# A change to a kernel

A Trainium2 kernel in Tile for eight cores. Each change is traced through the code before it is run; then its result is given, and at the end why.

## The inputs

From the reference program:

~~~python
D_MODEL = 1024
BATCH = 1
SEQ = 256
DEPTH = 1
DEC_BATCH = 1
DEC_SEQ = 256
PAST_LEN = 128
N_META = 16
GRID_W = 64
CONV_WIDTH = 512
CONV_GROUPS = 8
CONV_KERNEL = 3
N_HEADS = 8
N_KV_HEADS = 2
Q_PER_KV = N_HEADS // N_KV_HEADS
HEAD_DIM = 64
AXIS_DIM = HEAD_DIM // 2
ROPE_THETA = 10000.0
Q_BLOCK = 128
ATTN_WIDTH = N_HEADS * HEAD_DIM
KV_WIDTH = N_KV_HEADS * HEAD_DIM
MIX_WIDTH = CONV_WIDTH + ATTN_WIDTH
IN_WIDTH = 3 * CONV_WIDTH + ATTN_WIDTH + 2 * KV_WIDTH
IN_SPLITS = [CONV_WIDTH, 2 * CONV_WIDTH, 3 * CONV_WIDTH,
             3 * CONV_WIDTH + ATTN_WIDTH, 3 * CONV_WIDTH + ATTN_WIDTH + KV_WIDTH]
PEER_HEADS = 8
PEER_NKEYS = 128
PEER_EXPERTS = PEER_NKEYS * PEER_NKEYS
PEER_QDIM = 256
PEER_HALF = PEER_QDIM // 2
PEER_TOPK = 16
PEER_CHUNK = 256
EPS = 1e-6
kernel_name = 'hymba_conv_gqa_peer_encoder'
_drawn_inputs = setup_float32
def setup_float32(seed: int = 0) -> dict:
    key = jax.random.key(0)
    ks = jax.random.split(key, 16)
    nrm = jax.random.normal
    f32 = jnp.float32
    return {
        'x_prompt': nrm(ks[0], (BATCH, SEQ, D_MODEL), f32),
        'x_sample': nrm(ks[1], (DEC_BATCH, DEC_SEQ, D_MODEL), f32),
        'meta_tokens': nrm(ks[2], (N_META, D_MODEL), f32),
        'norm_mix_g': 1.0 + 0.05 * nrm(ks[3], (DEPTH, D_MODEL), f32),
        'w_in': nrm(ks[4], (DEPTH, D_MODEL, IN_WIDTH), f32) * D_MODEL ** -0.5,
        'conv_w': nrm(ks[5], (DEPTH, CONV_KERNEL, CONV_WIDTH), f32) * CONV_KERNEL ** -0.5,
        'q_norm_g': 1.0 + 0.05 * nrm(ks[6], (DEPTH, HEAD_DIM), f32),
        'k_norm_g': 1.0 + 0.05 * nrm(ks[7], (DEPTH, HEAD_DIM), f32),
        'conv_out_g': 1.0 + 0.05 * nrm(ks[8], (DEPTH, CONV_WIDTH), f32),
        'attn_out_g': 1.0 + 0.05 * nrm(ks[9], (DEPTH, ATTN_WIDTH), f32),
        'w_out': nrm(ks[10], (DEPTH, MIX_WIDTH, D_MODEL), f32) * MIX_WIDTH ** -0.5,
        'norm_ffn_g': 1.0 + 0.05 * nrm(ks[11], (DEPTH, D_MODEL), f32),
        'peer_wq': nrm(ks[12], (DEPTH, D_MODEL, PEER_HEADS * PEER_QDIM), f32) * D_MODEL ** -0.5,
        'peer_subkeys': nrm(ks[13], (DEPTH, PEER_HEADS, 2, PEER_NKEYS, PEER_HALF), f32) * PEER_HALF ** -0.5,
        'peer_u': nrm(ks[14], (DEPTH, PEER_EXPERTS, D_MODEL), f32) * D_MODEL ** -0.5,
        'peer_v': nrm(ks[15], (DEPTH, PEER_EXPERTS, D_MODEL), f32) * 0.25,
    }
def setup_float32(seed=0):
    import zlib
    import numpy as np
    out = dict(_drawn_inputs(seed))
    spreads = {}
    factors = {}
    for name, (base, spread) in spreads.items():
        noise = np.random.default_rng([zlib.crc32(name.encode()), seed]).standard_normal(out[name].shape)
        drawn = base * np.exp(spread * noise) if base else spread * noise
        out[name] = __import__('jax').numpy.asarray(drawn.astype(out[name].dtype))
    for name, factor in factors.items():
        out[name] = (out[name] * factor).astype(out[name].dtype)
    return out
def setup_inputs():
    return {k: jnp.asarray(v).astype(jnp.bfloat16) for k, v in setup_float32(0).items()}
~~~

## The kernel

This version passes the check below. Parts that the changes do not touch are left out, as marked.

~~~python
import math
import numpy as np
import ml_dtypes
import concourse.bass as bass
import concourse.tile as tile
from concourse import mybir
from concourse.kernels.custom_comms.mesh import (
    tile_mesh_allgather_device,
    tile_mesh_alltoall_device,
    tile_mesh_reducescatter_device,
)
AF = mybir.ActivationFunctionType
OP = mybir.AluOpType
AX = mybir.AxisListType
BF = mybir.dt.bfloat16
F32 = mybir.dt.float32
EPS = 1e-6
ALL = ("core_a", "core_b", "hbm")
GROUPS = [list(range(8))]
def input_shard_spec():
    return {
        "conv_w": (None, None, ALL),
        "conv_out_g": (None, ALL),
        "attn_out_g": (None, ALL),
        "w_out": (None, None, ALL),
        "norm_ffn_g": (None, ALL),
        "peer_wq": (None, None, ALL),
        "peer_subkeys": (None, ALL, None, None, None),
        "peer_u": (None, ALL, None),
        "peer_v": (None, ALL, None),
    }
# ... lines 32 to 44 stand in the diff
    t = np.arange(256)
    ang = np.zeros((64, 256))
# ... lines 47 to 61 stand in the diff
    ident_np, consts_np = _tables()
    ident_d = nc.inline_tensor(ident_np, name="ident_table")
    consts_d = nc.inline_tensor(consts_np, name="mix_consts")
    pid = nc.sync.partition_id()
    x_in = [ins["x_prompt"], ins["x_sample"]]
    w_in = ins["w_in"]
    pools = []
    def open_pool(cm):
        p = cm.__enter__()
        pools.append(cm)
        return p
    sb = open_pool(tc.sbuf_pool(name="sb", bufs=1))
    pre_cm = tc.sbuf_pool(name="pre", bufs=1)
    pre = pre_cm.__enter__()
    pst_cm = tc.sbuf_pool(name="prestream", bufs=2)
    pst = pst_cm.__enter__()
    ident = sb.tile([128, 128], BF, name="ident")
    nc.sync.dma_start(out=ident[:], in_=ident_d[:, :])
    ident = ident[:]
    gin = pre.tile([128, 8], BF, name="gin")
    nc.gpsimd.dma_start(out=gin[:], in_=ins["norm_mix_g"][0, :].rearrange("(k p) -> p k", p=128), allow_slow_non_contiguous=True)
    xraw = pre.tile([128, 4, 1024], BF, name="xraw")
    for i in range(4):
        s, h = divmod(i, 2)
        nc.sync.dma_start(out=xraw[:, i, :], in_=x_in[s][0, h * 128 : (h + 1) * 128, :])
    xmeta = pre.tile([16, 1024], BF, name="xmeta")
    nc.gpsimd.dma_start(out=xmeta[:], in_=ins["meta_tokens"][:, :])
    wsb = pre.tile([128, 8, 3, 2, 64], BF, name="wsb")
    wv = w_in[0].rearrange("(k p) n -> p k n", p=128)
    kvi = pid // 4
    starts = [[512 + pid * 64, 1536 + pid * 64], [1024 + pid * 64, 2048 + kvi * 64], [pid * 64, 2176 + kvi * 64]]
# ... lines 93 to 120 stand in the diff
    nc.sync.dma_start(out=wout[64:128], in_=wo[1])
    xs = pre.tile([128, 4, 128], BF, name="xs")
    for s in range(2):
        nc.sync.dma_start(
# ... lines 125 to 207 stand in the diff
    sq = pre.tile([128, 2, 528], BF, name="sq")
# ... lines 209 to 364 stand in the diff
    po_ = open_pool(tc.sbuf_pool(name="post", bufs=1, reuse_waits="tile"))
    st = open_pool(tc.sbuf_pool(name="poststream", bufs=2, reuse_waits="tile"))
    rt = open_pool(tc.sbuf_pool(name="route", bufs=4, reuse_waits="tile"))
# ... lines 368 to 379 stand in the diff
    Hs = po_.tile([128, 16, 512], BF, name="Hs")
    Gi = [po_.tile([128, 8, 256], BF, name=f"Gi{tt}") for tt in range(4)]
    Ss, JRs, last_exp = [], [], []
    def norms(s):
        c2 = slice(2 * s, 2 * s + 2)
# ... lines 385 to 392 stand in the diff
        psl = pw_.tile([128, 256], F32, tag="w", name="psl")
# ... lines 394 to 406 stand in the diff
            nc.vector.tensor_tensor(
                xn[:, 2 * g : 2 * g + 2, cs],
                hall[:, s, 2 * g : 2 * g + 2, 0:256],
                hrb[:, cs].unsqueeze(1).broadcast_to([128, 2, 256]),
                op=OP.mult,
            )
    def route(tt):
        S = Ss[tt]
        A = rt.tile([128, 2, 16], F32, name="A")
        S2 = rt.tile([128, 2, 128], F32, name="Sx")
        for p in range(2):
            nc.vector.max(out=A[:, p, 0:8], in_=S[:, p, :])
        for p in range(2):
            nc.vector.match_replace(out=S2[:, p, :], in_to_replace=A[:, p, 0:8], in_values=S[:, p, :], imm_value=-3.0e38)
        for p in range(2):
            nc.vector.max(out=A[:, p, 8:16], in_=S2[:, p, :])
        nA = rt.tile([128, 2], F32, name="nA")
        nc.vector.tensor_scalar(out=nA[:], in0=A[:, :, 0], scalar1=-1.0, scalar2=None, op0=OP.mult)
        Ex = rt.tile([128, 2, 128], BF, name="Ex")
        W = rt.tile([128, 2, 4], F32, name="W")
        for p in range(2):
            nc.scalar.activation(Ex[:, p, :], S[:, p, :], AF.Exp, bias=nA[:, p : p + 1])
            nc.scalar.activation(W[:, p, :], A[:, p, 0:4], AF.Exp, bias=nA[:, p : p + 1])
        C = rt.tile([128, 100], F32, name="C")
        nc.vector.tensor_tensor(
            C[:, 0:64].rearrange("p (r k) -> p r k", r=4),
            A[:, 0, 0:4].unsqueeze(2).broadcast_to([128, 4, 16]),
            A[:, 1, :].unsqueeze(1).broadcast_to([128, 4, 16]),
            op=OP.add,
        )
        nc.vector.tensor_tensor(
            C[:, 64:100].rearrange("p (k r) -> p k r", k=3),
            A[:, 1, 0:3].unsqueeze(2).broadcast_to([128, 3, 12]),
            A[:, 0, 4:16].unsqueeze(1).broadcast_to([128, 3, 12]),
            op=OP.add,
        )
        T = rt.tile([128, 16], F32, name="T")
        C2 = rt.tile([128, 100], F32, name="C2")
        nc.vector.max(out=T[:, 0:8], in_=C[:])
        nc.vector.match_replace(out=C2[:], in_to_replace=T[:, 0:8], in_values=C[:], imm_value=-3.0e38)
        nc.vector.max(out=T[:, 8:16], in_=C2[:])
        nT = rt.tile([128, 1], F32, name="nT")
        nc.vector.tensor_scalar(out=nT[:], in0=T[:, 0:1], scalar1=-1.0, scalar2=None, op0=OP.mult)
        Zt = rt.tile([128, 16], F32, name="Zt")
        Z = rt.tile([128, 1], F32, name="Z")
        last_exp.append(nc.scalar.activation(Zt[:], T[:], AF.Exp, bias=nT[:], accum_out=Z[:]))
        mx = rt.tile([128, 1], F32, name="mx")
        nc.vector.tensor_reduce(out=mx[:], in_=A[:].rearrange("p a k -> p (a k)"), axis=AX.X, op=OP.max, apply_absolute_value=True)
        th = rt.tile([128, 1], F32, name="th")
        nc.vector.scalar_tensor_tensor(out=th[:], in0=mx[:], scalar=-float(2.0**-21), in1=T[:, 15:16], op0=OP.mult, op1=OP.add)
        tau = rt.tile([128, 2, 4], F32, name="tau")
        nc.vector.tensor_scalar(out=tau[:], in0=A[:, :, 0:4], scalar1=th[:], scalar2=-1.0, op0=OP.subtract, op1=OP.mult)
        E1x = rt.tile([128, 128], BF, name="E1x")
        nc.vector.scalar_tensor_tensor(out=E1x[:], in0=S[:, 0, :], scalar=A[:, 0, 3:4], in1=Ex[:, 0, :], op0=OP.is_lt, op1=OP.mult)
        nc.vector.reciprocal(Z[:], Z[:])
        Wz = rt.tile([128, 2, 4], F32, name="Wz")
        nc.vector.tensor_scalar(out=Wz[:], in0=W[:], scalar1=Z[:], scalar2=None, op0=OP.mult)
        JI = rt.tile([128, NROW, 2, 128], BF, name="JI")
        for r in range(4):
            eng = nc.gpsimd if r < 3 else nc.vector
            eng.tensor_scalar(out=JI[:, r, 1, :], in0=S[:, 0, :], scalar1=A[:, 0, r : r + 1], scalar2=Wz[:, 0, r : r + 1], op0=OP.is_equal, op1=OP.mult)
        for r in range(3):
            eng = nc.gpsimd if r < 2 else nc.vector
            eng.tensor_scalar(out=JI[:, 4 + r, 0, :], in0=S[:, 1, :], scalar1=A[:, 1, r : r + 1], scalar2=Wz[:, 1, r : r + 1], op0=OP.is_equal, op1=OP.mult)
        for r in range(4):
            nc.vector.scalar_tensor_tensor(out=JI[:, r, 0, :], in0=S[:, 1, :], scalar=tau[:, 0, r : r + 1], in1=Ex[:, 1, :], op0=OP.is_ge, op1=OP.mult)
        for r in range(3):
            nc.vector.scalar_tensor_tensor(out=JI[:, 4 + r, 1, :], in0=S[:, 0, :], scalar=tau[:, 1, r : r + 1], in1=E1x[:], op0=OP.is_ge, op1=OP.mult)
        JR = st.tile([8 * NROW, 16, 256], BF, name="JR")
        tile_mesh_alltoall_device(
            tc, JR[:], JI[:].rearrange("p r a n -> p r (a n)"), "R (S t) r c -> S (R r) t c", replica_groups=GROUPS, stream=f"ji{tt % 2}"
        )
        JRs.append(JR)
    def gates(tt):
        JR = JRs[tt]
        Gs = st.tile([128, 128, 16], BF, name="Gs")
        for q in range(4):
            pgt = pg.tile([128, 4, 128], F32, name="pgt")
            for l in range(4):
                t = q * 4 + l
                nc.tensor.matmul(pgt[:, l, :], lhsT=JR[:, t, 0:128], rhs=JR[:, t, 128:256], start=True, stop=True)
            dst = Gs[:, :, q * 4 : (q + 1) * 4]
            src = pgt[:].rearrange("p t i -> p i t")
            if q % 2 == 0:
                nc.vector.tensor_copy(dst, src)
            else:
                nc.scalar.copy(dst, src)
        tile_mesh_alltoall_device(
            tc, Gi[tt][:], Gs[:].rearrange("p (s i) t -> p s (i t)", s=8), "R p S f -> S p R f", replica_groups=GROUPS, stream=f"g{tt % 2}"
        )
    NRAW = 8
    def expert(e):
# ... lines 499 to 501 left out
        if e < NRAW:
            nc.scalar.copy(Hs[:, e, :], pt[:])
        else:
            g = nc.scalar.activation(Hs[:, e, :], pt[:], AF.Gelu)
            dep(g, last_exp[-1], NOSYNC, "act table order")
    def value(tt):
        ts_ = slice(tt * 128, (tt + 1) * 128)
        a = st.tile([128, 16, 8, 16], BF, name="a")
        nc.vector.tensor_tensor(
            a[:], Hs[:, :, ts_].rearrange("p e (r t) -> p e r t", r=8), Gi[tt][:].rearrange("p r (e t) -> p e r t", e=16), op=OP.mult
        )
        part = st.tile([128, 1024], BF, name="part")
        for hh in range(2):
# ... lines 515 to 519 left out
            nc.scalar.copy(part[:, hh * 512 : (hh + 1) * 512], pvt[:])
        red = st.tile([128, 128], BF, name="red")
        tile_mesh_reducescatter_device(tc, red[:], part[:], "R t (S d) -> S t d", replica_groups=GROUPS)
        nc.vector.tensor_tensor(red[:], red[:], hres[:, tt, :], op=OP.add)
        fin = st.tile([128, 8, 128], BF, name="fin")
        tile_mesh_allgather_device(tc, fin[:], red[:], "R t d -> S t R d", replica_groups=GROUPS, stream="fin")
        s, h = divmod(tt, 2)
        nc.sync.dma_start(out=outs[s][0, h * 128 : (h + 1) * 128, :], in_=fin[:].rearrange("p r d -> p (r d)"))
    with tc.manual_schedule(engines={mybir.EngineType.PE}):
# ... lines 529 to 536 left out
        vview = ins["peer_v"][0].rearrange("(e p) d -> p e d", p=128)
        for q in range(8):
            d = nc.sync.dma_start(out=vsb[:, q * 2 : (q + 1) * 2, :], in_=vview[:, q * 2 : (q + 1) * 2, :])
            dep(d, red, SYNC, "after the exchange of h")
        for tt in range(4):
            route(tt)
# ... lines 543 to 547 left out
        for e in range(0, NRAW, 2):
            g = nc.scalar.activation(Hs[:, e : e + 2, :], Hs[:, e : e + 2, :], AF.Gelu)
            dep(g, last_exp[-1], NOSYNC, "act table order")
        value(0)
        gates(3)
        for tt in range(1, 4):
            value(tt)
    for cm in reversed(pools):
        cm.__exit__(None, None, None)
~~~

## The check

Each version is built for the chip and then run in the instruction-level simulator with its race detector on. The run must end, and the outputs must be finite and agree with the reference within bounds. A version can fail by a data race, a semaphore race, a deadlock, NaN or inf, wrong values, a read of memory that it has not written, or a refusal by the build. The simulator fills memory that was never written with NaN and refuses most reads of bytes that still belong to an earlier tile. Tile gives a tile its slot at its first write; tiles of one tag take their slots in the order in which the code first writes them, while other ready work may be reordered; a deadlock over slots is found when the kernel is built. The race detector takes semaphore waits and drains, with what follows from them, as order. Queue order serves between TensorE's matmuls and transposes, except in the row-tile case below; on another engine it does not order a compute instruction's write after an earlier compute instruction's read, whatever the distance. It also counts as data races, when nothing orders them, two engines on one PSUM bank and 32-partition quadrant, reads included; two matmuls from different row tiles of one tiling mode into one bank and quadrant; and two Pool instructions in which different Q7 cores both read or both write the same 16 partitions, the cores being counted from each operand's start partition. A wait on an engine's compute instruction covers its earlier compute instructions. Most reads of SBUF or PSUM bytes last written under another tensor's name are refused, padding included.

## Change 1, to the kernel above

~~~diff
--- before.py
+++ after.py
@@ -32,13 +32,10 @@
 def _tables():
     bf = ml_dtypes.bfloat16
     ident = np.eye(128, dtype=np.float32)
-    blk = np.zeros((128, 128), np.float32)
-    blk[:64, :64] = 1.0
-    blk[64:, 64:] = 1.0
-    rot = np.zeros((128, 128), np.float32)
+    rot = np.zeros((64, 64), np.float32)
     for b in range(2):
         for i in range(16):
-            m = 64 + b * 32 + i
+            m = b * 32 + i
             rot[m + 16, m] = -1.0
             rot[m, m + 16] = 1.0
     freqs = 10000.0 ** (-np.arange(0, 32, 2, dtype=np.float64) / 32)
@@ -47,15 +44,7 @@
     for i in range(16):
         ang[i] = ang[i + 16] = (t // 64) * freqs[i]
         ang[32 + i] = ang[48 + i] = (t % 64) * freqs[i]
-    cos = np.ones((128, 528), np.float32)
-    sin = np.zeros((128, 528), np.float32)
-    for s in range(2):
-        cos[64:, s * 256 : (s + 1) * 256] = np.cos(ang)
-        sin[64:, s * 256 : (s + 1) * 256] = np.sin(ang)
-    blka = np.zeros((128, 128), np.float32)
-    blka[:64, 64:] = EPS
-    blka[64:, 64:] = 1.0
-    consts = np.concatenate([blk, blka, rot, cos, sin], axis=1).astype(bf)
+    consts = np.concatenate([np.zeros((64, 64)), rot, np.cos(ang), np.sin(ang)], axis=1).astype(bf)
     return ident.astype(bf), consts
 def kernel(tc, ins, outs):
     nc = tc.nc
@@ -93,28 +82,26 @@
     for a in (1, 0, 2):
         for b in range(2):
             nc.sync.dma_start(out=wsb[:, :, a, b, :], in_=wv[:, :, bass.ds(starts[a][b], 64)])
-    consts = pre.tile([128, 1440], BF, name="consts")
-    nc.gpsimd.dma_start(out=consts[:], in_=consts_d[:, :])
-    blk = consts[:, 0:128]
-    blka = consts[:, 128:256]
-    rotm = consts[:, 256:384]
-    cosT = consts[:, 384:912]
-    sinT = consts[:, 912:1440]
+    consts = pre.tile([128, 640], BF, name="consts")
+    nc.gpsimd.dma_start(out=consts[64:128], in_=consts_d[:, :])
+    rotm = consts[:, 0:128]
+    cosT = consts[:, 128:384]
+    sinT = consts[:, 384:640]
     small = pre.tile([128, 8], BF, name="small")
     nc.gpsimd.dma_start(out=small[64:128, 0:1], in_=ins["q_norm_g"][0, :].unsqueeze(1))
     nc.gpsimd.dma_start(out=small[64:128, 1:2], in_=ins["k_norm_g"][0, :].unsqueeze(1))
+    nc.gpsimd.dma_start(out=small[0:64, 4:7], in_=ins["conv_w"][0].rearrange("k c -> c k"), allow_slow_non_contiguous=True)
     nc.gpsimd.dma_start(out=small[0:64, 2:3], in_=ins["conv_out_g"][0, :].unsqueeze(1))
     nc.gpsimd.dma_start(out=small[64:128, 2:3], in_=ins["attn_out_g"][0, :].unsqueeze(1))
     nc.gpsimd.dma_start(out=small[:, 3:4], in_=ins["norm_ffn_g"][0, :].unsqueeze(1))
-    nc.gpsimd.dma_start(out=small[0:64, 4:7], in_=ins["conv_w"][0].rearrange("k c -> c k"), allow_slow_non_contiguous=True)
     uraw = pre.tile([128, 16, 1024], BF, name="uraw")
     uview = ins["peer_u"][0].rearrange("(e p) d -> p e d", p=128)
-    for q in range(8):
-        nc.sync.dma_start(out=uraw[:, q * 2 : (q + 1) * 2, :], in_=uview[:, q * 2 : (q + 1) * 2, :])
-    subk = pre.tile([128, 2, 128], BF, name="subk")
-    nc.sync.dma_start(out=subk[:], in_=ins["peer_subkeys"][0, 0].rearrange("p n c -> n p c"))
-    wq = pre.tile([128, 8, 256], BF, name="wq")
-    nc.sync.dma_start(out=wq[:], in_=ins["peer_wq"][0].rearrange("(k p) n -> p k n", p=128))
+    udma = []
+    def load_u(n):
+        for _ in range(n):
+            q = len(udma)
+            udma.append(nc.sync.dma_start(out=uraw[:, q * 2 : (q + 1) * 2, :], in_=uview[:, q * 2 : (q + 1) * 2, :]))
+    load_u(2)
     wout = pre.tile([128, 8, 128], BF, name="wout")
     wo = ins["w_out"][0].rearrange("(h c p) d -> h p c d", h=2, p=64)
     nc.sync.dma_start(out=wout[0:64], in_=wo[0])
@@ -125,83 +112,109 @@
             out=xs[:, 2 * s : 2 * s + 2, :],
             in_=x_in[s][0].rearrange("(t p) d -> p t d", p=128)[:, :, bass.ds(pid * 128, 128)],
         )
-    epst = sb.tile([128, 1], F32, name="epst")
-    nc.vector.memset(epst[:], EPS)
-    ones = sb.tile([128, 128], BF, name="ones")
+    load_u(2)
+    subk = pre.tile([128, 2, 128], BF, name="subk")
+    nc.sync.dma_start(out=subk[:], in_=ins["peer_subkeys"][0, 0].rearrange("p n c -> n p c"))
+    wq = pre.tile([128, 8, 256], BF, name="wq")
+    nc.sync.dma_start(out=wq[:], in_=ins["peer_wq"][0].rearrange("(k p) n -> p k n", p=128))
+    load_u(4)
+    ones = sb.tile([128, 512], BF, name="ones")
     nc.vector.memset(ones[:], 1.0)
     warm = pre.tile([128, 1], F32, name="warm")
-    nc.scalar.activation(warm[:], epst[:], AF.Sqrt)
+    nc.scalar.activation(warm[:], ones[:, 0:1], AF.Exp)
     smallf = sb.tile([128, 8], F32, name="smallf")
-    nc.vector.tensor_copy(smallf[64:128, 0:2], small[64:128, 0:2])
-    nc.vector.tensor_copy(smallf[:, 2:4], small[:, 2:4])
-    nc.vector.tensor_copy(smallf[0:64, 4:7], small[0:64, 4:7])
+    nc.gpsimd.tensor_copy(smallf[64:128, 0:2], small[64:128, 0:2])
+    nc.gpsimd.tensor_copy(smallf[0:64, 4:7], small[0:64, 4:7])
+    H = slice(64, 128)
+    L = slice(0, 64)
+    dg = pre.tile([128, 2, 128], BF, name="dg")
+    rq = pre.tile([128, 2, 128], BF, name="rq")
+    dcv = pre.tile([64, 3, 64], BF, name="dcv")
+    for b in (1, 0):
+        nc.gpsimd.tensor_scalar(out=dg[H, b, :], in0=ident[H], scalar1=smallf[H, b : b + 1], scalar2=1.0, op0=OP.mult, op1=OP.mult)
+        nc.gpsimd.tensor_scalar(out=rq[H, b, :], in0=rotm[H], scalar1=smallf[H, b : b + 1], scalar2=1.0, op0=OP.mult, op1=OP.mult)
+    for k in range(3):
+        nc.gpsimd.tensor_scalar(out=dcv[:, k, :], in0=ident[L, 0:64], scalar1=smallf[L, 4 + k : 5 + k], scalar2=1.0, op0=OP.mult, op1=OP.mult)
+    nc.gpsimd.tensor_copy(smallf[:, 2:4], small[:, 2:4])
+    vpad = pre.tile([128, 5, 128], BF, name="vpad")
+    nc.gpsimd.memset(vpad[:], 0.0)
+    ub = pre.tile([64, 2, 258], BF, name="ub")
+    nc.gpsimd.memset(ub[:], 0.0)
     uT = sb.tile([128, 16, 8, 128], BF, name="uT")
     weff = sb.tile([128, 8, 256], BF, name="weff")
     hres = sb.tile([128, 4, 128], F32, name="hres")
     vsb = sb.tile([128, 16, 1024], BF, name="vsb")
     hall = sb.tile([128, 2, 8, 264], BF, name="hall")
+    I32 = mybir.dt.int32
+    dep = lambda a, b, cls, why: tc.add_manual_dep(a.ins, b.ins.name, mybir.DependencyInfo(cls, mybir.DependencyReason.DATA), reason=why)
+    NOSYNC = mybir.DependencyClass.NoSync
+    SYNC = mybir.DependencyClass.Sync
+    def rsqrt(pool, v, n, tag):
+        y = pool.tile([128, n], F32, name=f"rs_{tag}")
+        a = pool.tile([128, n], F32, name=f"ra_{tag}")
+        nc.vector.tensor_scalar(out=y[:].bitcast(I32), in0=v.bitcast(I32), scalar1=-0.5, scalar2=1597463007.0, op0=OP.mult, op1=OP.add)
+        for _ in range(3):
+            nc.vector.scalar_tensor_tensor(out=a[:], in0=y[:], scalar=-0.5, in1=y[:], op0=OP.mult, op1=OP.mult)
+            nc.vector.tensor_tensor(a[:], a[:], v, op=OP.mult)
+            nc.vector.scalar_tensor_tensor(out=y[:], in0=a[:], scalar=1.5, in1=y[:], op0=OP.add, op1=OP.mult)
+        return y
+    ms_cm = tc.manual_schedule(engines={mybir.EngineType.PE, mybir.EngineType.Activation, mybir.EngineType.DVE})
+    ms_cm.__enter__()
     pp_cm = tc.psum_pool(name="pp", bufs=1)
     pp = pp_cm.__enter__()
     def bank(i, shape, dt=F32):
         return pp.tile(shape, dt, tag=f"b{i}", name=f"b{i}")
-    def trbank():
-        return pp.tile([128, 8, 128], BF, tag="tr", name="tr", bufs=2)
+    def trbank(shape=[128, 8, 128], dt=BF):
+        return pp.tile(shape, dt, tag="tr", name="tr", bufs=2)
+    sm = bank("s", [128, 512])
+    def warmup(n):
+        for _ in range(n):
+            wu = pp.tile([128, 512], F32, tag="u", name="wu", bufs=2)
+            nc.tensor.matmul(wu[:], lhsT=ones[:, 0:128], rhs=ones[:], start=True, stop=True)
     nu = [0]
-    def u_transposes(n):
-        for _ in range(n):
+    def u_transposes(engs, pool=None, tag="u", bufs=2):
+        for g in engs:
             e = nu[0]
-            if e >= 16:
-                return
             nu[0] += 1
-            ptu = pp.tile([128, 8, 128], BF, tag="u", name="ptu", bufs=1)
+            ptu = (pool or pp).tile([128, 8, 128], BF, tag=tag, name="ptu", bufs=bufs)
             for k in range(8):
                 nc.tensor.transpose(ptu[:, k, :], uraw[:, e, k * 128 : (k + 1) * 128], ident)
-            if e % 2 == 0:
+            if g == "v":
                 nc.vector.tensor_copy(uT[:, e], ptu[:])
             else:
                 nc.scalar.copy(uT[:, e], ptu[:])
-    H = slice(64, 128)
-    L = slice(0, 64)
+    def cols_bc(dst, r, n, out_bank, meta=None):
+        for i in range(n):
+            if i % 2 == 0:
+                nc.vector.tensor_scalar(out=dst[:, i, :], in0=ones[:, 0:128], scalar1=r[:, i : i + 1], scalar2=None, op0=OP.mult)
+            else:
+                nc.scalar.activation(dst[:, i, :], ones[:, 0:128], AF.Copy, scale=r[:, i : i + 1])
+        for i in range(n):
+            if i < 4:
+                nc.tensor.matmul(out_bank[:, i * 128 : (i + 1) * 128], lhsT=dst[:, i, :], rhs=ident, start=True, stop=True)
     xT = pre.tile([128, 8, 528], BF, name="xT")
-    ssq = pre.tile([128, 8], F32, name="ssq")
+    ssq = pre.tile([128, 5], F32, name="ssq")
     nc.vector.memset(ssq[:], 1.0)
+    warmup(4)
     for i in range(4):
         ptr = trbank()
         for k in range(8):
             nc.tensor.transpose(ptr[:, k, :], xraw[:, i, k * 128 : (k + 1) * 128], ident)
+        warmup(2)
         nc.vector.tensor_tensor(xT[:, :, i * 128 : (i + 1) * 128], ptr[:], gin[:].unsqueeze(2).broadcast_to([128, 8, 128]), op=OP.mult)
         junk = pst.tile([128, 1024], BF, name="junk")
         nc.scalar.activation(junk[:], xraw[:, i, :], AF.Square, accum_out=ssq[:, i : i + 1])
     ptr = trbank()
     for k in range(8):
         nc.tensor.transpose(ptr[:, k, 0:16], xmeta[:, k * 128 : (k + 1) * 128], ident[0:16, 0:16])
+    warmup(2)
     nc.vector.tensor_tensor(xT[:, :, 512:528], ptr[:, :, 0:16], gin[:].unsqueeze(2).broadcast_to([128, 8, 16]), op=OP.mult)
     junk = pst.tile([128, 1024], BF, name="junk")
-    nc.vector.scalar_tensor_tensor(out=junk[0:16], in0=xmeta[:], scalar=1.0, in1=xmeta[:], op0=OP.mult, op1=OP.mult, accum_out=ssq[0:16, 4:5])
-    rstd = pre.tile([128, 8], F32, name="rstd")
-    nc.scalar.activation(rstd[:], ssq[:], AF.Sqrt, bias=epst[:], scale=1.0 / 1024)
-    nc.vector.reciprocal(rstd[:], rstd[:])
-    prb = bank(3, [128, 512])
-    pmeta = bank(4, [128, 4, 16])
+    nc.scalar.activation(junk[0:16], xmeta[:], AF.Square, accum_out=ssq[0:16, 4:5])
+    nc.vector.tensor_scalar(out=ssq[:], in0=ssq[:], scalar1=1.0 / 1024, scalar2=EPS, op0=OP.mult, op1=OP.add)
+    rstd = rsqrt(pre, ssq[:], 5, "x")
+    prb = bank(2, [128, 512])
     rcols = pre.tile([128, 5, 128], BF, name="rcols")
-    for i in range(5):
-        n = 128 if i < 4 else 16
-        nc.vector.tensor_scalar(out=rcols[0:n, i, :], in0=ones[0:n, :], scalar1=rstd[0:n, i : i + 1], scalar2=None, op0=OP.mult)
-        if i < 4:
-            nc.tensor.matmul(prb[:, i * 128 : (i + 1) * 128], lhsT=rcols[:, i, :], rhs=ident, start=True, stop=True)
-        else:
-            nc.tensor.matmul(pmeta[:, 3, :], lhsT=rcols[0:16, i, :], rhs=ident[0:16, 0:16], start=True, stop=True)
-    rbc = pre.tile([128, 528], F32, name="rbc")
-    nc.scalar.copy(rbc[:, 0:512], prb[:])
-    nc.scalar.copy(rbc[:, 512:528], pmeta[:, 3, :])
-    cosq = pre.tile([128, 2, 528], BF, name="cosq")
-    sinq = pre.tile([128, 2, 528], BF, name="sinq")
-    rq = pre.tile([128, 2, 128], BF, name="rq")
-    for b in range(2):
-        sc = 0.125 if b == 0 else 1.0
-        nc.gpsimd.tensor_scalar(out=cosq[64:128, b, :], in0=cosT[64:128], scalar1=smallf[64:128, b : b + 1], scalar2=sc, op0=OP.mult, op1=OP.mult)
-        nc.gpsimd.tensor_scalar(out=sinq[64:128, b, :], in0=sinT[64:128], scalar1=sc, scalar2=None, op0=OP.mult)
-        nc.gpsimd.tensor_scalar(out=rq[64:128, b, :], in0=rotm[64:128], scalar1=smallf[64:128, b : b + 1], scalar2=None, op0=OP.mult)
     qk = pre.tile([128, 2, 528], BF, name="qk")
     gv = pre.tile([128, 528], BF, name="gv")
     dsts = [qk[:, 0], qk[:, 1], gv[:]]
@@ -209,156 +222,218 @@
     t1 = pre.tile([128, 2, 528], BF, name="t1")
     t2 = pre.tile([128, 2, 528], BF, name="t2")
     qkf = pre.tile([128, 2, 528], BF, name="qkf")
-    rsk = pre.tile([128, 528], F32, name="rsk")
-    rsq = pre.tile([128, 4], F32, name="rsq")
-    for a in (1, 0, 2):
+    rbc = pre.tile([128, 528], F32, name="rbc")
+    zps = {}
+    def zmm(a):
         zp = bank(a, [128, 512])
+        zps[a] = zp
         for k in range(8):
             lw = wsb[:, k, a].rearrange("p b c -> p (b c)")
             nc.tensor.matmul(zp[:], lhsT=lw, rhs=xT[:, k, 0:512], start=(k == 0), stop=(k == 7))
         for k in range(8):
             lw = wsb[:, k, a].rearrange("p b c -> p (b c)")
-            nc.tensor.matmul(pmeta[:, a, :], lhsT=lw, rhs=xT[:, k, 512:528], start=(k == 0), stop=(k == 7))
-        dst = dsts[a]
-        nc.vector.tensor_tensor(dst[:, 0:512], zp[:], rbc[:, 0:512], op=OP.mult)
-        nc.vector.tensor_tensor(dst[:, 512:528], pmeta[:, a, :], rbc[:, 512:528], op=OP.mult)
-    for b in (1, 0):
-        w = 528 if b == 1 else 512
-        nc.scalar.activation(sq[H, b, 0:w], qk[H, b, 0:w], AF.Square)
-        prt = bank(b, [128, 512])
-        nc.tensor.matmul(prt[:], lhsT=rq[H, b], rhs=qk[H, b, 0:512], start=True, stop=True)
-        if b == 1:
-            pss = bank(3, [128, 512])
-            pxm = bank(4, [128, 4, 16])
-            nc.tensor.matmul(pss[:], lhsT=blk[H], rhs=sq[H, b, 0:512], start=True, stop=True)
-            nc.tensor.matmul(pxm[:, 0], lhsT=blk[H], rhs=sq[H, b, 512:528], start=True, stop=True)
-            nc.tensor.matmul(pxm[:, 1], lhsT=rq[H, b], rhs=qk[H, b, 512:528], start=True, stop=True)
-            nc.scalar.activation(rsk[H, 0:512], pss[H], AF.Sqrt, bias=epst[H], scale=1.0 / 64)
-            nc.scalar.activation(rsk[H, 512:528], pxm[H, 0], AF.Sqrt, bias=epst[H], scale=1.0 / 64)
-            nc.vector.reciprocal(rsk[H], rsk[H])
-            nc.vector.tensor_tensor(t2[H, b, 512:528], pxm[H, 1], sinq[H, b, 512:528], op=OP.mult)
-        else:
-            pqs = bank(3, [128, 4])
-            for i in range(4):
-                nc.tensor.matmul(pqs[:, i : i + 1], lhsT=sq[H, 0, i * 128 : (i + 1) * 128], rhs=ones[H, 0:1], start=True, stop=True)
-            nc.scalar.activation(rsq[:], pqs[:], AF.Sqrt, bias=epst[:], scale=1.0 / 64)
-            nc.vector.reciprocal(rsq[:], rsq[:])
-        nc.vector.tensor_tensor(t1[H, b, 0:w], qk[H, b, 0:w], cosq[H, b, 0:w], op=OP.mult)
-        nc.vector.tensor_tensor(t2[H, b, 0:512], prt[H], sinq[H, b, 0:512], op=OP.mult)
-        if b == 1:
-            nc.vector.tensor_tensor(t1[H, b, 0:w], t1[H, b, 0:w], t2[H, b, 0:w], op=OP.add)
-            nc.vector.tensor_tensor(qkf[H, b, 0:w], t1[H, b, 0:w], rsk[H, 0:w], op=OP.mult)
-        else:
-            nc.vector.tensor_tensor(qkf[H, b, 0:w], t1[H, b, 0:w], t2[H, b, 0:w], op=OP.add)
-    vpad = pre.tile([128, 5, 128], BF, name="vpad")
-    nc.gpsimd.memset(vpad[:], 1.0)
-    ptr = trbank()
+            nc.tensor.matmul(sm[:, a * 16 : a * 16 + 16], lhsT=lw, rhs=xT[:, k, 512:528], start=(k == 0), stop=(k == 7))
+    def zevac(a):
+        nc.vector.tensor_tensor(dsts[a][:, 0:512], zps[a][:], rbc[:, 0:512], op=OP.mult)
+        nc.vector.tensor_tensor(dsts[a][:, 512:528], sm[:, a * 16 : a * 16 + 16], rbc[:, 512:528], op=OP.mult)
+    zmm(1)
+    cols_bc(rcols, rstd, 5, prb)
+    nc.tensor.matmul(sm[:, 48:64], lhsT=rcols[0:16, 4, :], rhs=ident[0:16, 0:16], start=True, stop=True)
+    nc.scalar.copy(rbc[:, 0:512], prb[:])
+    nc.scalar.copy(rbc[:, 512:528], sm[:, 48:64])
+    zevac(1)
+    zmm(0)
+    s2 = lambda ap: ap.rearrange("p (s t) -> p s t", s=2)
+    tb = lambda ap: ap.unsqueeze(1).broadcast_to([64, 2, 256])
+    nc.scalar.activation(sq[H, 1, :], qk[H, 1, :], AF.Square)
+    nc.vector.tensor_tensor(s2(t1[H, 1, 0:512]), s2(qk[H, 1, 0:512]), tb(cosT[H]), op=OP.mult)
+    nc.vector.tensor_tensor(s2(t2[H, 1, 0:512]), s2(qk[H, 1, 0:512]), tb(sinT[H]), op=OP.mult)
+    for i in range(5):
+        lo = i * 128 if i < 4 else 400
+        nc.tensor.matmul(sm[:, 64 + i : 65 + i], lhsT=sq[H, 1, lo : lo + 128], rhs=ones[H, 0:1], start=True, stop=True)
+    prk = bank(0 + 1, [128, 512])
+    nc.tensor.matmul(prk[:], lhsT=dg[H, 1], rhs=t1[H, 1, 0:512], start=True, stop=False)
+    nc.tensor.matmul(prk[:], lhsT=rq[H, 1], rhs=t2[H, 1, 0:512], start=False, stop=True)
+    nc.tensor.matmul(sm[:, 80:96], lhsT=dg[H, 1], rhs=qk[H, 1, 512:528], start=True, stop=True)
+    vk = pre.tile([128, 5], F32, name="vk")
+    nc.vector.tensor_scalar(out=vk[:], in0=sm[:, 64:69], scalar1=1.0 / 64, scalar2=EPS, op0=OP.mult, op1=OP.add)
+    rsk = rsqrt(pre, vk[:], 5, "k")
+    rkc = pre.tile([128, 5, 128], BF, name="rkc")
+    prs = trbank([128, 512], F32)
+    cols_bc(rkc, rsk, 5, prs)
+    nc.tensor.matmul(sm[:, 96:112], lhsT=rkc[:, 4, :], rhs=ident[:, 112:128], start=True, stop=True)
+    zevac(0)
+    zmm(2)
+    rkb = pre.tile([128, 528], F32, name="rkb")
+    nc.scalar.copy(rkb[H, 0:512], prs[H])
+    nc.scalar.copy(rkb[H, 512:528], sm[H, 96:112])
+    nc.gpsimd.tensor_tensor(s2(t1[H, 0, 0:512]), s2(qk[H, 0, 0:512]), tb(cosT[H]), op=OP.mult)
+    nc.vector.tensor_tensor(s2(t2[H, 0, 0:512]), s2(qk[H, 0, 0:512]), tb(sinT[H]), op=OP.mult)
+    nc.scalar.activation(sq[H, 0, 0:512], qk[H, 0, 0:512], AF.Square)
+    nc.vector.tensor_tensor(qkf[H, 1, 0:512], prk[H], rkb[H, 0:512], op=OP.mult)
+    nc.vector.tensor_tensor(qkf[H, 1, 512:528], sm[H, 80:96], rkb[H, 512:528], op=OP.mult)
     for i in range(4):
-        nc.tensor.transpose(ptr[:, i, :], gv[:, i * 128 : (i + 1) * 128], ident)
-    nc.tensor.transpose(ptr[0:16, 4, :], gv[:, 512:528], ident)
-    nc.scalar.copy(vpad[:, 0:4, 64:128], ptr[:, 0:4, 64:128])
-    nc.scalar.copy(vpad[0:16, 4, 64:128], ptr[0:16, 4, 64:128])
-    ymine = pre.tile([128, 512], BF, name="ymine")
-    yall = pre.tile([128, 2, 8, 256], BF, name="yall")
-    def conv():
-        ub = pre.tile([64, 2, 258], BF, name="ub")
-        nc.gpsimd.memset(ub[:], 0.0)
-        gc3 = qk[L, 0, 0:512].rearrange("p (s t) -> p s t", s=2)
-        hc3 = qk[L, 1, 0:512].rearrange("p (s t) -> p s t", s=2)
-        nc.vector.tensor_tensor(ub[:, :, 1:257], gc3, hc3, op=OP.mult)
-        for s in range(2):
-            nc.vector.tensor_tensor(ub[:, s, 0:1], qk[L, 0, 527:528], qk[L, 1, 527:528], op=OP.mult)
-        cv = pre.tile([64, 2, 256], BF, name="cv")
-        nc.vector.tensor_scalar(out=cv[:], in0=ub[:, :, 0:256], scalar1=smallf[L, 4:5], scalar2=None, op0=OP.mult)
-        nc.vector.scalar_tensor_tensor(out=cv[:], in0=ub[:, :, 1:257], scalar=smallf[L, 5:6], in1=cv[:], op0=OP.mult, op1=OP.add)
-        nc.vector.scalar_tensor_tensor(out=cv[:], in0=ub[:, :, 2:258], scalar=smallf[L, 6:7], in1=cv[:], op0=OP.mult, op1=OP.add)
-        cy = pre.tile([64, 512], BF, name="cy")
-        nc.vector.tensor_tensor(cy[:], cv[:].rearrange("p s t -> p (s t)"), gv[L, 0:512], op=OP.mult)
-        csq = pre.tile([64, 512], BF, name="csq")
-        nc.scalar.activation(csq[:], cy[:], AF.Square)
-        pcs = bank(4, [128, 512])
-        nc.tensor.matmul(pcs[:], lhsT=blk[L], rhs=csq[:], start=True, stop=True)
-        crs = pre.tile([64, 512], F32, name="crs")
-        nc.scalar.activation(crs[:], pcs[L], AF.Sqrt, bias=epst[L], scale=1.0 / 64)
-        nc.vector.reciprocal(crs[:], crs[:])
-        nc.vector.scalar_tensor_tensor(out=ymine[L], in0=cy[:], scalar=smallf[L, 2:3], in1=crs[:], op0=OP.mult, op1=OP.mult)
-    conv()
+        nc.tensor.matmul(sm[:, 112 + i : 113 + i], lhsT=sq[H, 0, i * 128 : (i + 1) * 128], rhs=ones[H, 0:1], start=True, stop=True)
+    prq = bank(0, [128, 512])
+    nc.tensor.matmul(prq[:], lhsT=dg[H, 0], rhs=t1[H, 0, 0:512], start=True, stop=False)
+    nc.tensor.matmul(prq[:], lhsT=rq[H, 0], rhs=t2[H, 0, 0:512], start=False, stop=True)
+    vq = pre.tile([128, 4], F32, name="vq")
+    nc.vector.tensor_scalar(out=vq[:], in0=sm[:, 112:116], scalar1=64.0 * EPS, scalar2=None, op0=OP.add)
+    rsq = rsqrt(pre, vq[:], 4, "q")
+    nc.scalar.copy(qkf[H, 0, 0:512], prq[H])
+    zevac(2)
+    nc.gpsimd.tensor_tensor(ub[:, :, 1:257], s2(qk[L, 0, 0:512]), s2(qk[L, 1, 0:512]), op=OP.mult)
     for s in range(2):
-        pT = pre.tile([128, 3, 256], BF, name=f"pT{s}")
-        ppt = pp.tile([128, 3, 256], BF, tag="tr", name="ppt", bufs=2)
+        nc.gpsimd.tensor_tensor(ub[:, s, 0:1], qk[L, 0, 527:528], qk[L, 1, 527:528], op=OP.mult)
+    def scores_att(i):
+        s = i // 2
+        psc = bank(i % 2, [128, 272])
+        nc.tensor.matmul(psc[:, 0:256], lhsT=qkf[H, 0, i * 128 : (i + 1) * 128], rhs=qkf[H, 1, s * 256 : (s + 1) * 256], start=True, stop=True)
+        nc.tensor.matmul(psc[:, 256:272], lhsT=qkf[H, 0, i * 128 : (i + 1) * 128], rhs=qkf[H, 1, 512:528], start=True, stop=True)
+        return psc
+    zs = pre.tile([128, 4], F32, name="zs")
+    prb_ = [None] * 4
+    def softmax(i, psc):
+        nmax = pst.tile([128, 1], F32, name="nmax", bufs=4)
+        nc.vector.tensor_reduce(out=nmax[:], in_=psc[:], axis=AX.X, op=OP.max, negate=True)
+        nb = pst.tile([128, 1], F32, name="nb", bufs=4)
+        nc.vector.tensor_tensor(nb[:], nmax[:], rsq[:, i : i + 1], op=OP.mult)
+        pr = pst.tile([128, 272], BF, name="pr", bufs=4)
+        nc.scalar.activation(pr[:], psc[:], AF.Exp, bias=nb[:], scale=rsq[:, i : i + 1], accum_out=zs[:, i : i + 1])
+        prb_[i] = pr
+    po = bank(2, [128, 4, 128])
+    pT = pre.tile([128, 2, 3, 256], BF, name="pT")
+    def ptrans(s):
+        ppt = trbank([128, 3, 256])
         for h in range(2):
-            i = 2 * s + h
-            psc = bank(1 + h, [128, 272])
-            nc.tensor.matmul(psc[:, 0:256], lhsT=qkf[H, 0, i * 128 : (i + 1) * 128], rhs=qkf[H, 1, s * 256 : (s + 1) * 256], start=True, stop=True)
-            nc.tensor.matmul(psc[:, 256:272], lhsT=qkf[H, 0, i * 128 : (i + 1) * 128], rhs=qkf[H, 1, 512:528], start=True, stop=True)
-            nmax = pst.tile([128, 1], F32, name="nmax", bufs=4)
-            nc.vector.tensor_reduce(out=nmax[:], in_=psc[:], axis=AX.X, op=OP.max, negate=True)
-            nb = pst.tile([128, 1], F32, name="nb", bufs=4)
-            nc.vector.tensor_tensor(nb[:], nmax[:], rsq[:, i : i + 1], op=OP.mult)
-            pr = pst.tile([128, 272], BF, name="pr", bufs=4)
-            nc.scalar.activation(pr[:], psc[:], AF.Exp, bias=nb[:], scale=rsq[:, i : i + 1])
+            pr = prb_[2 * s + h]
             for j in range(2):
                 nc.tensor.transpose(ppt[:, j, h * 128 : (h + 1) * 128], pr[:, j * 128 : (j + 1) * 128], ident)
             nc.tensor.transpose(ppt[0:16, 2, h * 128 : (h + 1) * 128], pr[:, 256:272], ident)
-        nc.vector.tensor_copy(pT[:, 0:2], ppt[:, 0:2])
-        nc.vector.tensor_copy(pT[0:16, 2], ppt[0:16, 2])
-        po = bank(0 if s == 0 else 3, [128, 256])
-        nc.tensor.matmul(po[:], lhsT=vpad[:, 2 * s], rhs=pT[:, 0], start=True, stop=False)
-        nc.tensor.matmul(po[:], lhsT=vpad[:, 2 * s + 1], rhs=pT[:, 1], start=False, stop=False)
-        nc.tensor.matmul(po[:], lhsT=vpad[0:16, 4], rhs=pT[0:16, 2], start=False, stop=True)
-        osq = pst.tile([128, 256], BF, name="osq")
-        nc.scalar.activation(osq[:], po[:], AF.Square)
-        pyn = bank(1 if s == 0 else 2, [128, 256])
-        nc.tensor.matmul(pyn[:], lhsT=blka, rhs=osq[:], start=True, stop=True)
-        yrs = pst.tile([128, 256], F32, name="yrs")
-        nc.scalar.activation(yrs[H], pyn[H], AF.Sqrt, scale=1.0 / 64)
-        nc.vector.reciprocal(yrs[H], yrs[H])
+        nc.vector.tensor_copy(pT[:, s, 0:2], ppt[:, 0:2])
+        nc.scalar.copy(pT[0:16, s, 2], ppt[0:16, 2])
+    ssy = pre.tile([128, 4], F32, name="ssy")
+    ynat = pre.tile([128, 4, 128], BF, name="ynat")
+    ydg = pre.tile([128, 4, 128], BF, name="ydg")
+    vy = pre.tile([128, 4], F32, name="vy")
+    ymine = pre.tile([128, 512], BF, name="ymine")
+    yall = pre.tile([128, 2, 8, 256], BF, name="yall")
+    def attend(s):
+        c2 = slice(2 * s, 2 * s + 2)
+        for h in range(2):
+            i = 2 * s + h
+            hs = slice(h * 128, (h + 1) * 128)
+            nc.tensor.matmul(po[:, i, :], lhsT=pT[:, s, 0, hs], rhs=vpad[:, 2 * s], start=True, stop=False)
+            nc.tensor.matmul(po[:, i, :], lhsT=pT[:, s, 1, hs], rhs=vpad[:, 2 * s + 1], start=False, stop=False)
+            nc.tensor.matmul(po[:, i, :], lhsT=pT[0:16, s, 2, hs], rhs=vpad[0:16, 4], start=False, stop=True)
+        for h in range(2):
+            i = 2 * s + h
+            junk2 = pst.tile([128, 64], BF, name="junk2", bufs=4)
+            nc.scalar.activation(junk2[:], po[:, i, 64:128], AF.Square, accum_out=ssy[:, i : i + 1])
+        nc.vector.tensor_copy(ynat[:, c2, :], po[:, c2, :])
+        nc.vector.scalar_tensor_tensor(out=vy[:, c2], in0=zs[:, c2], scalar=64.0 * EPS, in1=zs[:, c2], op0=OP.mult, op1=OP.mult)
+        nc.vector.tensor_tensor(vy[:, c2], vy[:, c2], ssy[:, c2], op=OP.add)
+        ry = rsqrt(pre, vy[:, c2], 2, f"y{s}")
+        for h in range(2):
+            i = 2 * s + h
+            nc.vector.tensor_scalar(out=ydg[:, i, :], in0=ident, scalar1=ry[:, h : h + 1], scalar2=8.0, op0=OP.mult, op1=OP.mult)
+        pyt = trbank([128, 256], F32)
+        for h in range(2):
+            i = 2 * s + h
+            nc.tensor.matmul(pyt[:, h * 128 : (h + 1) * 128], lhsT=ynat[:, i, :], rhs=ydg[:, i, :], start=True, stop=True)
         cs = slice(s * 256, (s + 1) * 256)
-        nc.vector.scalar_tensor_tensor(out=ymine[H, cs], in0=po[H], scalar=smallf[H, 2:3], in1=yrs[H], op0=OP.mult, op1=OP.mult)
+        nc.scalar.activation(ymine[H, cs], pyt[H], AF.Copy, scale=smallf[H, 2:3])
         tile_mesh_allgather_device(tc, yall[:, s], ymine[:, cs], "R p f -> S p R f", replica_groups=GROUPS, stream=f"y{s}")
-    u_transposes(16)
-    ptr = trbank()
-    subT = pre.tile([128, 2, 128], BF, name="subT")
-    for p in range(2):
-        nc.tensor.transpose(ptr[:, p, :], subk[:, p, :], ident)
-    nc.vector.tensor_copy(subT[:], ptr[:, 0:2, :])
-    wqT = pre.tile([128, 2, 8, 128], BF, name="wqT")
-    for p in range(2):
+    p0 = scores_att(0)
+    p1 = scores_att(1)
+    ptv = trbank()
+    for i in range(4):
+        nc.tensor.transpose(ptv[:, i, :], gv[:, i * 128 : (i + 1) * 128], ident)
+    nc.tensor.transpose(ptv[0:16, 4, :], gv[:, 512:528], ident)
+    softmax(0, p0)
+    softmax(1, p1)
+    nc.scalar.copy(vpad[:, 0:4, 64:128], ptv[:, 0:4, 64:128])
+    nc.scalar.copy(vpad[0:16, 4, 64:128], ptv[0:16, 4, 64:128])
+    pcv = trbank([128, 512], F32)
+    for k in range(3):
+        nc.tensor.matmul(s2(pcv[0:64, :]), lhsT=dcv[:, k, :], rhs=ub[:, :, k : k + 256], start=(k == 0), stop=(k == 2))
+    cy = pre.tile([64, 512], BF, name="cy")
+    nc.vector.tensor_tensor(cy[:], pcv[0:64, :], gv[L, 0:512], op=OP.mult)
+    csq = pre.tile([64, 512], BF, name="csq")
+    ptrans(0)
+    p2 = scores_att(2)
+    p3 = scores_att(3)
+    nc.scalar.activation(csq[:], cy[:], AF.Square)
+    softmax(2, p2)
+    softmax(3, p3)
+    for i in range(4):
+        nc.tensor.matmul(sm[:, 128 + i : 129 + i], lhsT=csq[:, i * 128 : (i + 1) * 128], rhs=ones[L, 0:1], start=True, stop=True)
+    vc = pre.tile([128, 4], F32, name="vc")
+    nc.vector.tensor_scalar(out=vc[:], in0=sm[:, 128:132], scalar1=1.0 / 64, scalar2=EPS, op0=OP.mult, op1=OP.add)
+    rc = rsqrt(pre, vc[:], 4, "c")
+    rcc = pre.tile([128, 4, 128], BF, name="rcc")
+    pcb = trbank([128, 512], F32)
+    cols_bc(rcc, rc, 4, pcb)
+    nc.vector.scalar_tensor_tensor(out=ymine[L], in0=cy[:], scalar=smallf[L, 2:3], in1=pcb[L], op0=OP.mult, op1=OP.mult)
+    attend(0)
+    u_transposes("s")
+    ptrans(1)
+    u_transposes("s")
+    attend(1)
+    u_transposes("svs")
+    def wfold():
         ptr = trbank()
-        for k in range(8):
-            nc.tensor.transpose(ptr[:, k, :], wq[:, k, p * 128 : (p + 1) * 128], ident)
-        nc.scalar.copy(wqT[:, p], ptr[:])
-    for k in range(0, 8, 2):
-        pw = pp.tile([128, 2, 256], F32, tag="tr", name="pw", bufs=2)
-        for kk in range(2):
-            for p in range(2):
-                nc.tensor.matmul(pw[:, kk, p * 128 : (p + 1) * 128], lhsT=wqT[:, p, k + kk, :], rhs=subT[:, p, :], start=True, stop=True)
-        nc.vector.tensor_copy(weff[:, k : k + 2, :], pw[:])
+        subT = pre.tile([128, 2, 128], BF, name="subT")
+        for p in range(2):
+            nc.tensor.transpose(ptr[:, p, :], subk[:, p, :], ident)
+        nc.vector.tensor_copy(subT[:], ptr[:, 0:2, :])
+        wqT = pre.tile([128, 2, 8, 128], BF, name="wqT")
+        for p in range(2):
+            ptr = trbank()
+            for k in range(8):
+                nc.tensor.transpose(ptr[:, k, :], wq[:, k, p * 128 : (p + 1) * 128], ident)
+            if p:
+                nc.scalar.copy(wqT[:, p], ptr[:])
+            else:
+                nc.vector.tensor_copy(wqT[:, p], ptr[:])
+        for k in range(0, 8, 2):
+            pw = trbank([128, 2, 256], F32)
+            for kk in range(2):
+                for p in range(2):
+                    nc.tensor.matmul(pw[:, kk, p * 128 : (p + 1) * 128], lhsT=wqT[:, p, k + kk, :], rhs=subT[:, p, :], start=True, stop=True)
+            nc.vector.tensor_copy(weff[:, k : k + 2, :], pw[:])
     hT = pre.tile([128, 512], BF, name="hT")
-    for s in range(2):
+    phs = []
+    def hslice(s):
         cs = slice(s * 256, (s + 1) * 256)
-        ph = bank(0 if s == 0 else 4, [128, 256])
+        ph = bank(s, [128, 256])
+        phs.append(ph)
+        for i in range(2):
+            nc.tensor.matmul(ph[:, i * 128 : (i + 1) * 128], lhsT=xs[:, 2 * s + i, :], rhs=ident, start=(i == 0), stop=False)
         for c in range(8):
-            nc.tensor.matmul(ph[:], lhsT=wout[:, c, :], rhs=yall[:, s, c, :], start=(c == 0), stop=False)
-        for i in range(2):
-            nc.tensor.matmul(ph[:, i * 128 : (i + 1) * 128], lhsT=xs[:, 2 * s + i, :], rhs=ident, start=False, stop=(i == 1))
+            nc.tensor.matmul(ph[:], lhsT=wout[:, c, :], rhs=yall[:, s, c, :], start=False, stop=(c == 7))
         pay = pst.tile([128, 264], BF, name="pay")
-        nc.vector.memset(pay[:, 256:264].bitcast(F32), 0.0)
         hsq = pst.tile([128, 256], BF, name="hsq")
         nc.scalar.activation(hsq[:], ph[:], AF.Square)
+        nc.vector.memset(pay[:, 256:264].bitcast(F32), 0.0)
         nc.vector.tensor_scalar(out=pay[:, 0:256], in0=ph[:], scalar1=smallf[:, 3:4], scalar2=None, op0=OP.mult)
-        pq = bank(1 + s, [128, 2])
         for i in range(2):
-            nc.tensor.matmul(pq[:, i : i + 1], lhsT=hsq[:, i * 128 : (i + 1) * 128], rhs=ones[:, 0:1], start=True, stop=True)
-        nc.vector.tensor_copy(pay[:, 256:260].bitcast(F32), pq[:])
+            nc.tensor.matmul(sm[:, 136 + 2 * s + i : 137 + 2 * s + i], lhsT=hsq[:, i * 128 : (i + 1) * 128], rhs=ones[:, 0:1], start=True, stop=True)
+        nc.vector.tensor_copy(pay[:, 256:260].bitcast(F32), sm[:, 136 + 2 * s : 138 + 2 * s])
         tile_mesh_allgather_device(
             tc, hall[:, s].bitcast(mybir.dt.uint16), pay[:].bitcast(mybir.dt.uint16), "R p f -> S p R f", replica_groups=GROUPS, stream=f"h{s}"
         )
         nc.scalar.copy(hT[:, cs], ph[:])
-    prs = bank(3, [128, 4, 128], BF)
+    hslice(0)
+    u_transposes("v")
+    hslice(1)
+    wfold()
+    u_transposes("svsv")
+    prs = bank(2, [128, 4, 128], BF)
     for i in range(4):
         nc.tensor.transpose(prs[:, i, :], hT[:, i * 128 : (i + 1) * 128], ident)
     nc.vector.tensor_copy(hres[:], prs[:])
+    ms_cm.__exit__(None, None, None)
     pp_cm.__exit__(None, None, None)
     pst_cm.__exit__(None, None, None)
     pre_cm.__exit__(None, None, None)
@@ -368,12 +443,9 @@
     pw_ = open_pool(tc.psum_pool(name="pw", bufs=4))
     pg = open_pool(tc.psum_pool(name="pg", bufs=2))
     pv = open_pool(tc.psum_pool(name="pv", bufs=2))
-    dep = lambda a, b, cls, why: tc.add_manual_dep(a.ins, b.ins.name, mybir.DependencyInfo(cls, mybir.DependencyReason.DATA), reason=why)
-    NOSYNC = mybir.DependencyClass.NoSync
-    SYNC = mybir.DependencyClass.Sync
     NROW = 7
     hss = po_.tile([128, 4], F32, name="hss")
-    hrs = po_.tile([128, 4], F32, name="hrs")
+    hrs = [None, None]
     hrc = po_.tile([128, 4, 128], BF, name="hrc")
     hrb = po_.tile([128, 512], BF, name="hrb")
     xn = po_.tile([128, 8, 512], BF, name="xn")
@@ -385,8 +457,8 @@
         red = nc.vector.tensor_reduce(
             out=hss[:, c2], in_=hall[:, s, :, 256:260].bitcast(F32).rearrange("p r f -> p f r"), axis=AX.X, op=OP.add
         )
-        nc.scalar.activation(hrs[:, c2], hss[:, c2], AF.Sqrt, bias=epst[:], scale=1.0 / 1024)
-        nc.vector.reciprocal(hrs[:, c2], hrs[:, c2])
+        nc.vector.tensor_scalar(out=hss[:, c2], in0=hss[:, c2], scalar1=1.0 / 1024, scalar2=EPS, op0=OP.mult, op1=OP.add)
+        hrs[s] = rsqrt(po_, hss[:, c2], 2, f"h{s}")
         return red
     def scores(tt):
         s, h = divmod(tt, 2)
@@ -394,13 +466,13 @@
         for k in range(8):
             nc.tensor.matmul(psl[:], lhsT=hall[:, s, k, h * 128 : (h + 1) * 128], rhs=weff[:, k, :], start=(k == 0), stop=(k == 7))
         S = rt.tile([128, 2, 128], F32, name="S")
-        nc.scalar.activation(S[:].rearrange("p a n -> p (a n)"), psl[:], AF.Copy, scale=hrs[:, tt : tt + 1])
+        nc.scalar.activation(S[:].rearrange("p a n -> p (a n)"), psl[:], AF.Copy, scale=hrs[s][:, h : h + 1])
         Ss.append(S)
     def normalise(s):
         cs = slice(s * 256, (s + 1) * 256)
         pb = pw_.tile([128, 256], F32, tag="w", name="pb")
         for i in range(2):
-            nc.vector.tensor_scalar(out=hrc[:, 2 * s + i, :], in0=ones[:], scalar1=hrs[:, 2 * s + i : 2 * s + i + 1], scalar2=None, op0=OP.mult)
+            nc.vector.tensor_scalar(out=hrc[:, 2 * s + i, :], in0=ones[:, 0:128], scalar1=hrs[s][:, i : i + 1], scalar2=None, op0=OP.mult)
             nc.tensor.matmul(pb[:, i * 128 : (i + 1) * 128], lhsT=hrc[:, 2 * s + i, :], rhs=ident, start=True, stop=True)
         nc.scalar.copy(hrb[:, cs], pb[:])
         for g in range(4):
~~~

### Trace

**Step 1. The hunks in order.**
- `_tables`: `rot` becomes 64x64. The constants become `[zeros(64,64), rot, cos, sin]`, 64 rows by 640 columns. `blk` and `blka` go.
- Loads: `consts` is filled at partitions 64 to 127 only. The `conv_w` load moves up. The `uraw` loads go through `load_u`.
- Setup: `epst` goes and `ones` widens to 512. `smallf`, `dg`, `rq`, `dcv`, `vpad` and `ub` are made on Pool. `rsqrt` is new, as is `manual_schedule` on PE, ACT and DVE.
- PSUM: tags `bs`, `b0`, `b1`, `b2`, `tr` (2) and `u` (2).
- `u_transposes` now takes a string of engines, and its guard `if e >= 16: return` is removed.
- Projection, q/k norm, rotation, attention, conv, output norm and `hslice` are rewritten over `sm` and the rotating banks.
- Post part: `hrs` becomes two `rsqrt` tiles.

**Step 2. Constants and small vectors.** The width is 64+64+256+256 = 640, equal to `consts`. Is a row below 64 ever read? Uses are `rotm[H]`, `cosT[H]` and `sinT[H]`, all written. `smallf[H, 0:2]`, `smallf[L, 4:7]` and `smallf[:, 2:4]` are each written by Pool from loaded columns of `small`. The reads `smallf[H, b]`, `smallf[L, 4+k]`, `smallf[H, 2:3]` and `smallf[:, 3:4]` fall inside those. The Pool operands of `dg` and `rq` start at 64, and their `smallf` scalars were written by an operation starting at 64. Those of `dcv` start at 0. The overlapping bytes thus keep the same cores.

**Step 3. Rotation algebra.** The code now multiplies by sine before `rq`. Does that commute? `ang[i] = ang[i + 16]`, likewise for 32 and 48, and `rot` pairs m with m+16, so it does. For the meta columns `dg` alone is applied, which is right for cosine 1 and sine 0.

**Step 4. `rsqrt`.** The integer estimate, rounded through fp32, feeds three Newton rounds: a = -0.5·y·y·v, y = (a+1.5)·y. The inputs are positive, and `ssq` rows 16 and up of column 4 hold 1.0. Names `rs_x`, `rs_k`, `rs_q`, `rs_y0`, `rs_y1`, `rs_c` differ, so bufs=1 holds no slot in common. For q, `64.0 * EPS` is added to the plain sum, giving 0.125 times the old factor. This replaces the removed 0.125 in `cosq`.

**Step 5. PSUM space and slots.** Banks: 1+3+2+2 = 8, the whole memory. Can a tenant be written before its predecessor's last reader?
- `b1`: `zp(1)`, read by `zevac(1)`; `prk`, read into `qkf`; `p1`, read in `softmax(1)`; `p3`; `ph`. Each read precedes the next write.
- `b0`: `zp(0)`, `prq`, `p0`, `p2`, `ph`, likewise.
- `b2`: `prb`, copied to `rbc` before `zmm(2)`; then `po` after `zevac(2)`; then `prs` after `attend(1)`.
- `tr` from the key norm to `attend(1)`: `prs`, `ptv`, `pcv`, `ppt0`, `pcb`, `pyt0`, `ppt1`, `pyt1`. For example `ppt0` needs `ptv` or `pcv` free, and both `vpad` copies and `cy` stand before `ptrans(0)`.

No cycle appears.

**Step 6. Bank `bs`, many groups.** Each `start=True` clears bits over the bank, not data. Groups of `zmm` in `sm` run eight matmuls together with no other start between, so none loses a partial sum. Row tiles: columns 112 to 115 come from `sq[H, 0]` (rows 64 to 127), columns 128 to 131 from `csq` (rows 0 to 63), in one bank. What separates them? `vq` on DVE reads the first set after waiting for PE; `cy` comes later on DVE, `csq` on ACT needs `cy`, and the later matmuls need `csq`. That wait chain orders the two.

**Step 7. `hslice`.** The first matmul is `start=(i == 0)` over columns 0 to 127. For i=1 the start is false on columns 128 to 255. The Trainium skill's PSUM page says the first clears the bits of the whole bank in the written quadrants, so the second overwrites. The eight `wout` matmuls then add to both halves. Sound.

**Step 8. Attention and conv.** `zs` takes the sum of exponentials. `vy = 64·EPS·zs² + ssy` and the factor 8.0 in `ydg` give po / sqrt(ssy/64 + EPS·zs²), which is the old norm. `pyt` puts features on partitions, so `pyt[H]` is right. The zeros in `vpad` columns 0 to 63 only replace the old denominator columns. The conv is three shifted matmuls over `ub`, columns 0 to 257, all written by memset and products.

**Step 9. `uT`.** Who fills its 16 slices? The only writers are `nc.vector.tensor_copy(uT[:, e], ptu[:])` and `nc.scalar.copy(uT[:, e], ptu[:])`, one slice per character, with `e = nu[0]`. The calls in order:
- `u_transposes("s")` after `attend(0)`: e=0.
- `u_transposes("s")` after `ptrans(1)`: e=1.
- `u_transposes("svs")`: e=2, 3, 4.
- `u_transposes("v")` after `hslice(0)`: e=5.
- `u_transposes("svsv")` after `wfold()`: e=6, 7, 8, 9.

The sum is 1+1+3+1+4 = 10, where the old call was `u_transposes(16)`. Could another call stand unseen? Old lines 125 to 364 are printed whole: 125 to 207, the line `sq = ...` at 208, then 209 to 364. `pre`, which owns `uraw`, closes there. The `pool` argument hints at a later call, yet none is printed. The unchanged left-out lines are not guessed at; had one called the old integer form, the new `for g in engs` could not iterate over it.

So `uT[:, 10:16]` has no writer. `uT` lies in `sb`, opened first, so its six slices hold the simulator's NaN fill.

**Step 10. Is the missing part read?** `value` multiplies `Hs[:, :, ts_]` over all 16 `e`, with `Gi` rearranged at `e=16`. `expert(e)` evacuates `pt` into `Hs[:, e, :]`. Its matmul lines are left out; the printed code fills `uT` as the transposed `peer_u` and has no other operand for that product. From e=10 on, the matmul would take a stationary operand never written. The result would pass through Gelu into `Hs`, `part` and every output.

**Step 11. Remaining places.** `hrs[s][:, h : h + 1]` and `hrs[s][:, i : i + 1]` index the two-column tile properly. `ones[:, 0:128]` fits the widened tile. The loads through `load_u` total 2+2+4 = 8 and cover all of `uraw`.

**Step 12. Forecast.** The only fault found is certain on every schedule: ten of sixteen slices of `uT` are made. The first visible event should be the expert matmul reading `uT[:, 10]`, bytes never written. The resulting NaN is the second way the same fault could be named; unwritten memory is the more direct one.

Verdict before the run: it reads memory that it has not written, or goes out of bounds (chance of passing: 4 in 100).

### Result

The version read memory that it had not written, or went out of bounds.

~~~text
concourse.bass_interp.WorkerFailure: Worker process crashed during simulation: 1 (exit code 1), 2 (exit code 1), 3 (exit code 1), 4 (exit code 1), 5 (exit code 1), 7 (exit code 1), 8 (exit code 1)
Worker 1 raised RuntimeError: Attempt to read data for sbuf tensor uT_173 (id: 26) accessed memory that's uninitialized
(The other workers' errors are in this exception's `raised`, and on stderr.)
~~~

## Trying a fix

Step 9 found this fault: its count gives ten filled slices of `uT`, `e` 0 to 9. The message names `uT_173` in SBUF as uninitialized, matching `uT[:, 10:16]`. A repair can supply the six missing slices while `pp` and `pre` are open; the last printed call already stands there.

~~~diff
--- before.py
+++ after.py
@@ -429,5 +429,5 @@
     hslice(1)
     wfold()
-    u_transposes("svsv")
+    u_transposes("svsvsvsvsv")
     prs = bank(2, [128, 4, 128], BF)
     for i in range(4):
~~~

The calls now sum to 1+1+3+1+10 = 16, so every slice of `uT` is written, from `uraw` slices that the eight loads cover. No SBUF or PSUM is added: tag `u` keeps two slots, and each `ptu` is copied out before its slot is needed again. The remaining risk is a fault that the first one hid: a race among Pool operations starting at different partitions, or values past the bounds. Neither was found in the trace, so passing is likely. Chance of passing: 80 in 100.

The patched version passed the check.

The run confirms that six more characters in the last call cure the fault and that no second fault shows in the simulator; the patched version was not run on a chip. It does not show which read was refused first. All parts of the change stay. Each added character is one slice, which takes eight transposes and one copy. Under `manual_schedule` these six added slices stand before `prs` in the fixed order, so that tile comes later in it. No other printed place needs mending.

## Why change 1 failed

The rule that decides the case is that most reads of bytes never written are refused, here the read of `uT`; it comes from the message and from the statement of the check. Before the change, `u_transposes(16)` protected these lines: one integer count covered every slice of `uT`, and the guard `if e >= 16: return` capped it. On a chip (not run), leftover SBUF bytes would stand in for six sixteenths of this core's transposed `peer_u` rows, if the slices are consumed as the code implies.

The trace in hindsight. The forecast was right. Step 9 decided it by counting characters per call against the 16 slices. Steps 9 and 10 rested partly on left-out lines: step 9 on no unseen call to `u_transposes`, step 10 on the matmul inside `expert`. The result settles the first as far as the fault needs it, since some of `uT` stayed unwritten; that the reader is the expert matmul stays likely. The patched version adds only characters to one call, so its pass in the simulator agrees with the conclusions of the other steps, though it does not test each reason. The NaN path named in step 12 was not reached, because the read itself was refused.

To carry over. When a change spreads one loop over several calls, add up the trips of all the calls (here one per character) and compare the sum with the number of slices that are later read.
